# A change to a kernel

A Trainium2 kernel in raw Bass. Each change is traced through the code before it is run; then its result is given, and at the end why.

## The inputs

From the reference program:

~~~python
D_MODEL = 1024
BATCH = 1
SEQ = 512
DEPTH = 2
N_MIXERS = 2
NORM_EPS = 1e-6
GDN_K_HEADS = 8
GDN_V_HEADS = 16
GDN_HEAD_K = 128
GDN_HEAD_V = 128
GDN_CONV = 4
GDN_CHUNK = 64
GDN_QK = GDN_K_HEADS * GDN_HEAD_K
GDN_V = GDN_V_HEADS * GDN_HEAD_V
GDN_CONV_DIM = 2 * GDN_QK + GDN_V
GDN_PROJ = GDN_CONV_DIM + GDN_V + 2 * GDN_V_HEADS
SC_WIDTH = 2 * D_MODEL
SC_CONV = 3
SC_PROJ = 4 * SC_WIDTH
N_GDN_LAYERS = (DEPTH + 1) // 2
N_SC_LAYERS = DEPTH // 2
DEPTH_2 = 1
NSA_WIDTH = D_MODEL // 2
POOL_WIDTH = D_MODEL // 4
SGU_WIDTH = D_MODEL // 4
MIX_WIDTH = NSA_WIDTH + POOL_WIDTH + SGU_WIDTH
NSA_HEADS = 8
NSA_KV_GROUPS = 2
HEADS_PER_GROUP = NSA_HEADS // NSA_KV_GROUPS
HEAD_DIM = NSA_WIDTH // NSA_HEADS
KV_WIDTH = NSA_KV_GROUPS * HEAD_DIM
GATE_WIDTH = NSA_HEADS * 3
CMP_STRIDE = 16
CMP_LEN = 2 * CMP_STRIDE
CMP_HIDDEN = 2 * HEAD_DIM
SEL_BLOCK = 64
SEL_TOPK = 16
N_LOCAL_SEL = 2
SEL_RATIO = SEL_BLOCK // CMP_STRIDE
SEL_AGG = (1.0, 2.0, 2.0, 2.0, 1.0)
WINDOW = 512
def setup_inputs(seed=0):
    out = dict(first_inputs(seed))
    for name, value in second_inputs(seed + 1).items():
        if name != "x":
            out[name + "_2"] = value
    return out
def setup_inputs(seed=0):
    import zlib
    import numpy as np
    out = dict(_drawn_inputs(seed))
    spreads = {}
    factors = {'rel_bias_2': 3.515,
     'cmp_pos_2': 3.424,
     'cmp_b1_2': 41.045,
     'cmp_b2_2': 24.021,
     'sgu_norm_g_2': 2.728,
     'sgu_norm_b_2': 44.515,
     'conv_b_2': 8.0}
    for name, (base, spread) in spreads.items():
        noise = np.random.default_rng([zlib.crc32(name.encode()), seed]).standard_normal(out[name].shape)
        drawn = base * np.exp(spread * noise) if base else spread * noise
        out[name] = __import__('jax').numpy.asarray(drawn.astype(out[name].dtype))
    for name, factor in factors.items():
        out[name] = (out[name] * factor).astype(out[name].dtype)
    return out
~~~

## The kernel

This version passes the check below. Parts that the changes do not touch are left out, as marked.

~~~python
import itertools
import numpy as np
import concourse.bass as bass
from concourse import mybir
from contextlib import ExitStack
S = 512
D = 1024
P = 128
KD = D // P
NT = S // P
EPS = 1e-6
NEG = -1.0e30
KH, VH = 8, 16
# ... lines 14 to 30 left out
SLOT = 2048
def shape_constants():
    i = np.arange(P)
    row, col = i[:, None], i[None, :]
    parts = [np.eye(P), row <= col, np.where(row <= col, 0.0, NEG)]
# ... lines 36 to 54 left out
class Tally:
    def __init__(self, eng, sem):
        self.eng, self.sem, self.base, self.n = eng, sem, 0, 0
    def did(self, ins):
        ins.then_inc(self.sem, 1)
        self.n += 1
        return self.now()
# ... lines 62 to 67 left out
        self.base, self.n = self.start + i * per, 0
    def leave(self, times):
        assert self.n == self.per, (self.sem, self.n)
        self.base, self.n = self.start + times * self.per, 0
def build(nc, x, pre_norm_w, post_norm_w, gdn_w_in, gdn_conv_w, gdn_A_log, gdn_dt_bias, gdn_norm_w, gdn_w_out,
# ... lines 73 to 80 left out
    with ctx:
# ... lines 82 to 87 left out
        xT = sb("xT", P, KD, S)[:, :].rearrange("p (k s) -> p k s", k=KD)
        ring = sb("ring", P, 2, SLOT)[:, :].rearrange("p (r w) -> p r w", r=2)
        w_hi, w_lo = [sbr(n, 2 * SLOT).rearrange("p (r w) -> p r w", r=2) for n in ("w_hi", "w_lo")]
        h_hi, h_lo = [sbr(n, KD * S).rearrange("p (k s) -> p k s", k=KD) for n in ("h_hi", "h_lo")]
# ... lines 92 to 98 left out
        rs = sb("rs", P, S)
        sq = sb("sq", P, 2, S)[:, :].rearrange("p (r s) -> p r s", r=2)
# ... lines 101 to 104 left out
        ones = masks[:, 10, :]
        ARENA = 24160
        arena = sb("arena", P, ARENA)
        psum = [ctx.enter_context(nc.psum_tensor(f"bank{n}", [P, S], F32)) for n in range(8)]
# ... lines 109 to 123 left out
        PRE = [lambda k: cols[:, 4, k:k + 1], lambda k: cols[:, 4, 8 + k:9 + k],
               lambda k: cols[:, 4, 32 + k:33 + k], lambda k: cols[:, 4, 48 + k:49 + k], lambda k: cols[:, 4, 72 + k:73 + k]]
        POST = [lambda k: cols[:, 4, 16 + k:17 + k], lambda k: cols[:, 4, 24 + k:25 + k],
# ... lines 127 to 136 left out
        h_hi_ready = sem("h_hi_ready")
        ws_ready, ws_hi_ready = sem("ws_ready"), sem("ws_hi_ready")
        chunk_done = sem("chunk_done")
        act_out, dve_out = sem("act_out"), sem("dve_out")
        square_ready = sem("square_ready")
        square_used = sem("square_used")
        rms_ready = sem("rms_ready")
        h_ready = sem("h_ready")
        x_ready = sem("x_ready")
        act_step = sem("act_step")
# ... lines 147 to 211 left out
        y_T, _ = cut(VH * S, KD, S)
# ... lines 213 to 399 left out
        mem_v, at = cut(at, MT, D)
        mem_rows, at = cut(at, MT, D)
# ... lines 402 to 404 left out
        mem_junk = mem_T.rearrange("p k m -> p (k m)")[:, 0:D]
# ... lines 406 to 419 left out
        out_rows_sb, _ = cut(0, NT, D)
# ... lines 421 to 426 left out
        last_rows, _ = cut(NT * D, NT, D)
        row_sums, row_factors = small[:, 20:24], small[:, 24:28]
        x_bank = lambda n: psum[(0, 2)[n % 2]][:, :]
        y_bank = lambda n: psum[(1, 3, 6)[n % 3]][:, :]
# ... lines 431 to 436 stand in the diff
            (0, 0, gdn_conv_w[0].rearrange("t (c p) -> (t c) p", p=P), 128),
            (1, 0, sc_conv_w[0].rearrange("t (c p) -> (t c) p", p=P), 48),
# ... lines 439 to 446 left out
        for n, w in enumerate((mix_norm_pre_2, mix_norm_post_2, mem_norm_pre_2, mem_norm_kv_2, mem_norm_post_2,
# ... lines 448 to 458 left out
        def _(sp):
            st = {"n": 0}
            def slot_free(n):
                if n < 2:
                    return
                last = plan[n - 2]
                if last["kind"] == "split":
                    sp.wait_ge(split_ready, last["splits"])
                elif last["kind"] == "raw":
                    sp.wait_ge(chunk_done, last["read"])
                else:
                    sp.wait_ge(hid_done, 1 + (last["kind"] == "cmp1"))
# ... lines 471 to 480 left out
            wide = lambda n: (lambda r: r[:, 0:n * KD].rearrange("p (k c) -> p k c", k=KD))
# ... lines 482 to 614 left out
        def _(pe):
# ... lines 616 to 652 left out
            def chunk3(slot, c, at=None, release=False, tiles=range(KD), tile_wait=None):
                b = take_bank(at)
                product3(psum[b][:, :], lambda k: w_hi[:, slot, k * 256 + c:k * 256 + c + P],
                         lambda k: w_lo[:, slot, k * 256 + c:k * 256 + c + P],
                         lambda k: h_hi[:, k, :], lambda k: h_lo[:, k, :], release, tiles, tile_wait).then_inc(chunk_done, 1)
            def spare_chunk(slot, c, b, sums=False):
                product3(psum[b][:, :], lambda k: w_hi[:, slot, k * 256 + c:k * 256 + c + P],
                         lambda k: w_lo[:, slot, k * 256 + c:k * 256 + c + P],
                         lambda k: h_hi[:, k, :], lambda k: h_lo[:, k, :],
                         tile_wait=lambda k: norm_sum() if sums and k == KD // 2 else None).then_inc(chunk_done, 1)
                st["chunk"] += 1
            def rows3(t, w, n, c=0, b=None):
# ... lines 665 to 668 left out
                tok_t = slice(t * P, (t + 1) * P)
                product3(psum[b][:, 0:n], lambda k: h_hi[:, k, tok_t], lambda k: h_lo[:, k, tok_t],
                         lambda k: w[0](k)[:, c:c + n], lambda k: w[1](k)[:, c:c + n]).then_inc(chunk_done, 1)
            def norm_sum():
# ... lines 673 to 695 stand in the diff
                        later = [take_bank(None) for _ in range(2)]
                        slab1 = next_slab()
                        half_tile(slab1, later, 0)
                        continue
                    half_tile(slab1, later, k + (k > 4))
                    pe.wait_ge(h_ready, parts + k + 1)
                    low_products(slab, first, k)
                    if k == 4:
                        half_tile(slab1, later, 5)
                for n in range(KD + 1, 2 * KD):
                    half_tile(slab1, later, n)
                    if summed and n == 2 * KD - 2:
                        norm_sum()
            def half_tile(slab, banks, n):
                k, side = n // 2, n % 2
                b, w = banks[side], slice(k * 256 + P * side, k * 256 + P * side + P)
                pe.matmul(psum[b][:, :], w_hi[:, slab, w], h_hi[:, k, :], start=(k == 0), stop=False)
                pe.matmul(psum[b][:, :], w_hi[:, slab, w], h_lo[:, k, :], start=False, stop=False)
# ... lines 714 to 724 stand in the diff
                    mm = pe.matmul(psum[b][:, :], w_hi[:, slab, w], h_lo[:, k, :], start=False, stop=(k == KD - 1))
                    if k == KD - 1:
                        mm.then_inc(chunk_done, 1)
            def out_tile(tiles, a, pair, k, sides=(0, 1)):
                kt, last = min(KD, tiles - KD * a), (tiles - 1) // KD
                if k == 0 and sides[0] == 0:
                    st["slab"] = next_slab()
# ... lines 732 to 738 left out
                for side in sides:
                    o, w = psum[2 * pair + side][:, :], slice(k * 256 + P * side, k * 256 + P * side + P)
                    pe.matmul(o, w_hi[:, st["slab"], w], h_hi[:, k, :], start=(a == 0 and k == 0), stop=False)
                    pe.matmul(o, w_hi[:, st["slab"], w], h_lo[:, k, :], start=False, stop=False)
                    mm = pe.matmul(o, w_lo[:, st["slab"], w], h_hi[:, k, :], start=False, stop=(a == last and k == kt - 1))
                    if k == kt - 1:
                        mm.then_inc(chunk_done, 1)
                if pair == 3 and a < last and k < kt - 1:
# ... lines 747 to 749 left out
            def wide_out(tiles, summed=True):
                passes = (tiles + KD - 1) // KD
                for a in range(passes):
                    for pair in range(4):
                        for sides in ((0,), (1,)) if (a, pair) == (passes - 1, 3) else ((0, 1),):
# ... lines 755 to 761 stand in the diff
            pe.wait_ge(ident_in, 32)
            pe.transpose(psum[0][:, S - P:S - P + 16], par_rows[0:16, 4, :], ident[0:16, 0:16]).then_inc(turned, 1)
            pe.wait_ge(turned_used, 1)
# ... lines 765 to 772 left out
            def first_pair():
                slab = plan[0]["pair"]
                st["n"] += 1
                banks = [take_bank(None) for _ in range(2)]
                part = lambda w, n, k: w[:, slab, k * 256 + P * n:k * 256 + P * n + P]
                def high(n, k):
                    pe.matmul(psum[banks[n]][:, :], part(w_hi, n, k), h_hi[:, k, :], start=(k == 0), stop=False)
                    pe.matmul(psum[banks[n]][:, :], part(w_hi, n, k), h_lo[:, k, :], start=False, stop=False)
                pe.wait_ge(w_hi_ready, plan[0]["splits"])
                for k in range(KD):
                    pe.wait_ge(h_ready, k + 1)
# ... lines 784 to 789 left out
                for n in range(2):
                    for k in range(KD):
                        mm = pe.matmul(psum[banks[n]][:, :], part(w_lo, n, k), h_hi[:, k, :], start=False, stop=(k == KD - 1))
# ... lines 793 to 797 left out
            def token_logits():
                pe.wait_ge(ws_ready, 1)
                product3(psum[4][0:32, :], lambda k: ws_hi[:, k, :], lambda k: ws_lo[:, k, :],
                         lambda k: h_hi[:, k, :], lambda k: h_lo[:, k, :]).then_inc(ba_done, 1)
# ... lines 802 to 1014 left out
            def x_tiles_back(parts):
                for j, k in enumerate(parts):
# ... lines 1017 to 1026 left out
            for pair in range(4):
# ... lines 1028 to 1031 left out
                    x_tiles_back((4 * pair - 8, 4 * pair - 7))
                for sides in ((0,), (1,)) if pair == 3 else ((0, 1),):
                    for k in range(KD):
# ... lines 1035 to 1042 stand in the diff
                if n < 7:
                    spare_chunk(sc_slab, P * (n % 2), n, sums=(n == 4))
                else:
                    chunk3(sc_slab, P)
            sc_out_count = taken(plan[SC0 - 1]["end"])[1] - 1
            def sc_chunks(i, last=False):
                for n in range(8):
                    if n % 2 == 0:
                        pe.wait_ge(split_ready, plan[SC0]["splits"] + 4 * i + 4 + n // 2)
                    chunk3(n // 2 % 2, P * (n % 2), at=(sc_out_count + 8 * i + n + 5, n % 4), release=last and n == 7)
            for i in passes(pe, SC // 256 - 2):
                sc_chunks(i)
            sc_chunks(SC // 256 - 2, last=True)
# ... lines 1056 to 1058 left out
            slab = lambda pos, c: (lambda k: ring[:, pos, k * 256 + c:k * 256 + c + P])
            wide3 = lambda pos: [lambda k, w=w: w[:, pos, k * 256:k * 256 + 256] for w in (w_hi, w_lo)]
# ... lines 1061 to 1072 left out
            def pool_product(c):
                for f in range(2):
                    r = slice(64 * f, 64 * f + 64)
# ... lines 1076 to 1078 left out
            pe.wait_ge(*taken(plan[MIX0 - 1]["end"] - 1))
            for qi in range(NT):
                for h in range(ATT_H):
# ... lines 1082 to 1094 stand in the diff
            for t in range(1, NT):
                rows3(t, wide3(pos), 256, b=row_banks[t])
            pe.wait_ge(*taken(row_chunks))
# ... lines 1098 to 1107 left out
            product3(psum[b][0:24, :], lambda k: ws_hi[:, k, 0:24], lambda k: ws_lo[:, k, 0:24],
                     lambda k: h_hi[:, k, :], lambda k: h_lo[:, k, :]).then_inc(chunk_done, 1)
# ... lines 1110 to 1144 left out
            def value_rows(t):
                if t >= 2:
                    pe.wait_ge(act_out, v_rows_out + t - 2)
# ... lines 1148 to 1192 left out
            def pair_values(s, u):
# ... lines 1194 to 1197 left out
                if pair == 0:
                    pe.wait_ge(act_out, v_rows_out + NT - 1)
# ... lines 1200 to 1269 left out
            pe.wait_ge(h_ready, 32)
# ... lines 1271 to 1309 left out
                        chunk(lambda t: mem_v[:, t, HD * h + P * c:HD * h + P * c + P], MT, lambda t: mem_probT[:, 2 * (h % 2) + t, :], S)
            mem_slab = next_slab()
            chunk3(mem_slab, 0, tile_wait=lambda k: pe.wait_ge(*taken(head_chunk[k])))
# ... lines 1313 to 1321 stand in the diff
                    pe.wait_ge(split_ready, plan[FF1 + 2 + v]["splits"] + 2 * jj)
                    for s in range(2):
                        chunk3(v, P * s, at=(up_out_count + 4 * jj + 2 * v + s + 1, (FF0 + 2 * v + s) % 4), release=last and v + s == 2)
# ... lines 1325 to 1331 left out
            for jj in passes(pe, FK // 2 - 3):
                up_chunks(jj + 1)
            up_chunks(FK // 2 - 2, last=True)
# ... lines 1335 to 1341 stand in the diff
                for j in range(4):
                    mm = pe.transpose(x_bank(n)[:, j * P:(j + 1) * P], xT[:, 4 * (n // NT) + j, n % NT * P:(n % NT + 1) * P], ident)
                mm.then_inc(x_back_done, 1)
# ... lines 1345 to 1355 left out
            pe.wait_ge(square_used, base + KD - 1)
            for t in range(NT):
                pe.matmul(psum[5][:, t:t + 1], rs[:, t * P:(t + 1) * P], ones[:, 0:1], start=True, stop=True)
            pe.wait_ge(square_ready, base + KD)
            for t in range(NT):
                mm = pe.matmul(psum[4][:, t:t + 1], sq[:, (KD - 1) % 2, t * P:(t + 1) * P], ones[:, 0:1], start=True, stop=True)
# ... lines 1362 to 1366 left out
        def _(act):
            own = Tally(act, act_step)
            st = {"chunk": 0, "layer": 0, "used": 0}
            def logs_and_exps():
                act.preload_act_table_set("natural_log_exp_and_others")
            def split_hi(n, arrived=None, used=None, split=None):
# ... lines 1373 to 1379 left out
                act.activation(w_hi[:, plan[n]["pair"], :], ring[:, n % 2, :], ACT.Copy).then_inc(w_hi_ready, 1)
            def split_hi_half(n):
                act.wait_ge(slot_in[n % 2], plan[n]["arrived"])
                act.wait_ge(chunk_done, plan[n - 2]["end"] - 1)
                act.activation(side_of(w_hi[:, plan[n]["pair"], :], 0), side_of(ring[:, n % 2, :], 0), ACT.Copy).then_inc(w_hi_ready, 1)
            def inverse_rms(bank, out_, scale, done, tmp=None):
                own.did(act.activation(out_, bank, ACT.Ln, bias=eps, scale=scale))
# ... lines 1387 to 1396 stand in the diff
                    bank = psum[k if wide else n % 4][:, :]
                    if k % 2 == 0:
                        ahead(k // 2)
                    if k == KD - 2 and early is not None:
                        split_hi(early)
# ... lines 1402 to 1413 stand in the diff
                act.activation(h_hi[:, k, :], source, ACT.Copy).then_inc(out_hi, 1)
            def next_tiles(first, a, tiles, source, ready):
                for k in range(min(KD, tiles - KD * a)):
# ... lines 1417 to 1419 left out
                    else:
                        act.wait_ge(chunk_done, plan[first + 4 * a - 1]["end"])
                    out_high(k, source[:, KD * a + k, :], ready, KD * a + k + 1)
            def first_tiles(first, tiles, source, ready):
                for k in tiles:
                    if k < KD - 1:
                        st["used"] += 1
                        act.wait_ge(tile_used, st["used"])
                    else:
# ... lines 1429 to 1437 stand in the diff
                act.wait_ge(sum_done, st["layer"])
                inverse_rms(psum[7][:, :], rs[:, :], 1.0 / D, rms_ready)
            for m, row, src, n in sorted(par[:9], key=lambda p: p[0] != 4):
# ... lines 1441 to 1443 left out
            for t in range(NT):
                if t < NT - 1:
                    act.wait_ge(x_in[t], 16)
                    act.activation(x_scaled_rows[:, t, :], x_rows[:, t, :], ACT.Square, accum_out=ssq[:, 0, t:t + 1]).then_inc(x_summed, 1)
                act.wait_ge(x_summed, t + 1)
                own.did(act.activation(ssq[:, 1, t:t + 1], ssq[:, 0, t:t + 1], ACT.Ln, bias=eps, scale=1.0 / D))
                own.settle()
                act.activation(ssq[:, 1, t:t + 1], ssq[:, 1, t:t + 1], ACT.Exp, scale=-0.5).then_inc(x_rstd, 1)
            split_hi(0)
            act.wait_ge(turned_used, 1)
            for k in range(KD):
                act.wait_ge(x_turned, k + 1)
                act.activation(h_hi[:, k, :], psum[k][:, :], ACT.Copy, scale=PRE[0](k)).then_inc(h_hi_ready, 1)
# ... lines 1457 to 1460 left out
            for m, n in enumerate((128, 54, 88, 88, 88)):
# ... lines 1462 to 1494 left out
            def projected(g, n):
                c = st["chunk"]
                act.wait_ge(chunk_done, c + 1)
                if n < 8:
                    dst, channel_tile = conv_of(g, n)
                    act.activation(dst, psum[c % 4][:, :], ACT.Copy, scale=GCONV(TAPS - 1, channel_tile)).then_inc(act_out, 1)
                else:
                    if g == 0 and n == 8:
                        act.wait_ge(table_stored, 32)
                    act.activation(z_of(g, n - 8), psum[c % 4][:, :], ACT.Silu).then_inc(act_out, 1)
# ... lines 1505 to 1507 left out
            def table_copy(n):
                act.wait_ge(table_done, n + 1)
                act.activation(table[0:ATT_H, n // 2, 512 * (n % 2):512 * (n % 2) + 512], psum[6 + n % 2][0:ATT_H, :], ACT.Copy,
                               scale=(1.0, -1.0)[n // 2]).then_inc(table_out, 1)
# ... lines 1512 to 1538 left out
            def out_roots(g):
# ... lines 1540 to 1542 left out
                act.activation(ssq[:, 1, :], ssq[:, 1, :], ACT.Exp, scale=-0.5).then_inc(l2_rms, 1)
# ... lines 1544 to 1550 left out
            def query_sums(g, j):
                act.wait_ge(q_turned, 2 * g + j + 1)
                for t in range(NT):
                    rows = psum[2 + j][:, t * P:(t + 1) * P]
                    act.activation(rows, rows, ACT.Square, accum_out=square_sums(g)[:, 4 * j + t:4 * j + t + 1]).then_inc(q_summed, 1)
# ... lines 1556 to 1559 left out
            for g in range(GROUPS):
# ... lines 1561 to 1575 left out
                act.activation(roots, logs, ACT.Exp, scale=0.5).then_inc(key_logs, 1)
# ... lines 1577 to 1607 left out
                parts = (lambda v: v, lambda v: v.rearrange("p (t b c) -> p t b c", t=NT, b=2)[:, :, :, 0:32],
                         lambda v: v.rearrange("p (t c) -> p t c", t=NT)[:, :, 0:64])
                for lv in range(DEEP):
# ... lines 1611 to 1619 left out
                    for h in range(HG):
# ... lines 1621 to 1624 left out
                        act.activation(parts[lv](level_P(h))[lower_rows], parts[lv](psum[4 + h][:, :])[lower_rows], ACT.Copy,
                                       scale=-1.0).then_inc(p_ready, 1)
# ... lines 1627 to 1661 left out
            def x_tiles_back(c):
                for k in {3: range(4), 5: range(4, KD)}.get(c, ()):
                    act.wait_ge(x_back_done, k + 1)
                    act.activation(xT[:, k, :], psum[2 * (k // 4) + k % 2][:, :], ACT.Copy).then_inc(x_back, 1)
# ... lines 1666 to 1709 left out
            def out_of_bank(dst, func=ACT.Copy, scale=1.0, bank=None):
                c = st["chunk"]
                act.wait_ge(chunk_done, c + 1)
                act.activation(dst, psum[c % 4 if bank is None else bank][0:dst.shape[0], 0:dst.shape[1]], func, scale=scale).then_inc(act_out, 1)
# ... lines 1714 to 1751 left out
            act.activation(gate_T[0:24, :], gate_T[0:24, :], ACT.Exp, scale=-1.0).then_inc(gate_scaled, 1)
# ... lines 1753 to 1756 left out
            act.activation(small[:, 5:9], small[:, 5:9], ACT.Exp, scale=-0.5).then_inc(rstd_ready, 1)
# ... lines 1758 to 1769 left out
            def value_rows(t):
                act.wait_ge(chunk_done, st["chunk"] + 1)
                act.activation(att_v[:, t, :], psum[6 + t % 2][:, 0:256], ACT.Copy, scale=rs_col(t)).then_inc(act_out, 1)
# ... lines 1773 to 1778 left out
            def raise_head(s, p, f):
# ... lines 1780 to 1782 left out
                act.activation(e, e, ACT.Exp, bias=neg_max(m, f), scale=-1.0, accum_out=pair_sums(m)[:, f:f + 1]).then_inc(prob_ready, 1)
# ... lines 1784 to 1818 left out
            act.activation(small[:, 1:3], small[:, 1:3], ACT.Exp, scale=-0.5).then_inc(mem_rstd, 1)
            def mem_beside(k):
                if 3 <= k < 7:
                    for j in (2 * k - 6, 2 * k - 5):
                        act.wait_ge(mem_turned, j + 1)
                        act.activation(mem_T[:, j, :], psum[4 + j % 2][:, 0:MEM], ACT.Copy, scale=KVW(j)).then_inc(mem_turned_out, 1)
            def mem_keys(c):
                n = plan[MEM0 - 1]["end"] + c
                act.wait_ge(chunk_done, n + 1)
                act.activation(mem_k[:, c, :], psum[n % 4][:, 0:MEM], ACT.Copy).then_inc(act_out, 1)
            post_norm(2, beside=mem_beside, ahead=lambda pair: split_hi(XOUT + 2 + pair) if pair < 2 else None)
            def mem_between(k):
                if k in (0, 2, 3, 5, 6):
                    mem_keys((0, 2, 3, 5, 6).index(k))
                if k == 4:
                    act.wait_ge(q0_in, 16)
                    act.activation(w_hi[:, Q0["pair"], :], q0_slab, ACT.Copy).then_inc(w_hi_ready, 1)
# ... lines 1836 to 1843 left out
            def mem_values_out(n):
                c = value_chunk[n]
                act.wait_ge(chunk_done, c + 1)
                act.activation(mem_v[:, n % 2, n // 2 * 256:n // 2 * 256 + 256], psum[c % 4][:, 0:256], ACT.Copy).then_inc(act_out, 1)
# ... lines 1848 to 1850 left out
            for n in range(len(mem_units) + 4):
# ... lines 1852 to 1867 left out
                if n in head_out_at:
                    for k in (2 * head_out_at[n], 2 * head_out_at[n] + 1):
                        act.wait_ge(chunk_done, head_chunk[k] + 1)
                        act.activation(h_hi[:, k, :], psum[head_chunk[k] % 4][:, :], ACT.Copy).then_inc(out_hi, 1)
# ... lines 1872 to 1906 left out
            for k in range(KD):
# ... lines 1908 to 1911 left out
                if k < KD - 1:
                    act.activation(ff_y[:, k, :], psum[k][:, :], ACT.Copy, scale=POST[4](k)).then_inc(act_out, 1)
# ... lines 1914 to 1918 left out
            own.did(act.activation(row_factors, row_sums, ACT.Ln, bias=eps, scale=1.0 / D))
            own.settle()
            act.activation(row_factors, row_factors, ACT.Exp, scale=-0.5).then_inc(rms_ready, 1)
# ... lines 1922 to 1924 left out
        def _(dve):
            own = Tally(dve, dve_step)
            st = {"layer": 0, "hi": 0}
            def split_lo(n, count=None):
# ... lines 1929 to 1931 left out
                dve.tensor_tensor(w_lo[:, plan[n]["pair"], :], ring[:, n % 2, :], w_hi[:, plan[n]["pair"], :].bitcast(F32), ALU.subtract)\
                    .then_inc(split_ready, 1)
            def split_lo_halves(n):
                half = lambda v, side: side_of(v[:, plan[n]["pair"], :], side)
                raw = lambda side: side_of(ring[:, n % 2, :], side)
                dve.wait_ge(w_hi_ready, plan[n]["splits"])
                dve.tensor_tensor(half(w_lo, 0), raw(0), half(w_hi, 0).bitcast(F32), ALU.subtract)
                dve.wait_ge(chunk_done, plan[n - 2]["end"])
                own.did(dve.tensor_copy(half(w_hi, 1), raw(1)))
                own.settle()
                dve.wait_ge(split_ready, plan[n]["splits"] - 1)
                dve.tensor_tensor(half(w_lo, 1), raw(1), half(w_hi, 1).bitcast(F32), ALU.subtract).then_inc(split_ready, 1)
            def out_low(k, source, done=out_ready):
                st["hi"] += 1
                dve.wait_ge(out_hi, st["hi"])
                dve.tensor_tensor(h_lo[:, k, :], source, h_hi[:, k, :].bitcast(F32), ALU.subtract).then_inc(done, 1)
            def next_tiles(a, tiles, source):
# ... lines 1949 to 1956 stand in the diff
                    dve.wait_ge(square_ready, base + k + 1)
                    if k == 0:
                        dve.tensor_copy(rs[:, :], sq[:, 0, :]).then_inc(square_used, 1)
                    else:
                        dve.wait_ge(square_used, base + k)
                        dve.tensor_tensor(rs[:, :], rs[:, :], sq[:, k % 2, :], ALU.add).then_inc(square_used, 1)
                    beside(k)
            def post_norm(beside=lambda k: None, between=lambda k: None, ahead=lambda pair: None, second=None, third=None):
                layer = st["layer"]
# ... lines 1966 to 1985 stand in the diff
                    added(k)
                    between(k)
                low_part(KD - 1)
                dve.wait_ge(x_squared, 8 * layer + 8)
                for far in (1, 2, 4):
                    if far == 4 and third is not None:
                        split_lo(third)
                    for k in range(0, KD, 2 * far):
                        ins = dve.tensor_tensor(y_T[:, k, :], y_T[:, k, :], y_T[:, k + far, :], ALU.add)
                        if far < 4:
                            own.did(ins)
                    if far < 4:
                        own.settle()
# ... lines 1999 to 2005 stand in the diff
                    own.did(dve.tensor_scalar(dst, src, w, None, ALU.mult))
                else:
                    own.did(dve.tensor_scalar(dst, src, w, bias, ALU.mult, ALU.add))
                for s in range(1, taps):
                    own.settle()
                    ins = dve.scalar_tensor_tensor(out=dst[:, s:S], in0=src[:, 0:S - s], scalar=weight(taps - 1 - s),
                                                   in1=dst[:, s:S], op0=ALU.mult, op1=ALU.add)
# ... lines 2013 to 2028 left out
            dve.tensor_tensor_reduce(x_scaled_rows[:, NT - 1, :], x_rows[:, NT - 1, :], x_rows[:, NT - 1, :], 1.0, 0.0,
                                     ALU.mult, ALU.add, ssq[:, 0, NT - 1:NT]).then_inc(x_summed, 1)
# ... lines 2031 to 2033 left out
            for k in range(KD):
                dve.wait_ge(h_hi_ready, k + 1)
                dve.scalar_tensor_tensor(out=h_lo[:, k, :], in0=psum[k][:, :], scalar=PRE[0](k), in1=h_hi[:, k, :].bitcast(F32),
                                         op0=ALU.mult, op1=ALU.subtract).then_inc(h_ready, 1)
# ... lines 2038 to 2068 left out
            def token_columns():
# ... lines 2070 to 2076 left out
                dve.tensor_tensor(tmpA, tmpB, ln_beta, ALU.add).then_inc(tok_act, 1)
# ... lines 2078 to 2082 left out
            def convolved(g, n):
                dst, channel_tile = conv_of(g, n)
                src = psum[n % 4]
                dve.wait_ge(act_out, 12 * g + n + 1)
# ... lines 2087 to 2134 left out
            def gated_outs(g):
                dve.wait_ge(act_out, 12 * g + 12)
# ... lines 2137 to 2155 left out
            for g in range(GROUPS):
# ... lines 2157 to 2210 left out
                if ahead:
                    dve.wait_ge(h_ready, 8)
                    convolved(g + 1, 0)
                for c in range(NCH):
# ... lines 2215 to 2234 left out
                    for h in range(HG):
# ... lines 2236 to 2241 left out
                        if c < NCH - 1:
                            dve.scalar_tensor_tensor(out=state[:, h, :], in0=state[:, h, :], scalar=e_end[:, col:col + 1],
                                                     in1=psum[4 + h][:, P:2 * P], op0=ALU.mult, op1=ALU.add).then_inc(state_ready, 1)
                        dve.wait_ge(resid_ready, r0 + h + 1)
                        dve.tensor_tensor(v_T[:, h, i], v_T[:, h, i], psum[4 + h][:, 2 * P:3 * P], ALU.add).then_inc(scan_done, 1)
# ... lines 2247 to 2352 left out
            dve.tensor_reduce(var, sgu_t, AX.X, ALU.add).then_inc(var_ready, 1)
# ... lines 2354 to 2365 left out
            for shift, r0, c0 in ((1, 0, 0), (2, 64, 0), (4, 0, 1), (8, 64, 1)):
                parts = {(0, 0): [(0, P, 0, 2)], (64, 0): [(64, P, 0, 1), (0, P, 1, 2)], (0, 1): [(0, P, 1, 2)],
# ... lines 2368 to 2390 left out
            dve.tensor_tensor(sgu_v, sgu_v, sgu_gb[:, 1:2, :].to_broadcast([P, NT, 256]), ALU.add).then_inc(sgu_norm, 1)
# ... lines 2392 to 2467 left out
            def out_columns(n):
# ... lines 2469 to 2471 left out
                dve.tensor_tensor(h_lo[:, 0:4, i], psum[6 + n % 2][:, :].rearrange("p (c i) -> p c i", c=4),
                                  h_hi[:, 0:4, i].bitcast(F32), ALU.subtract).then_inc(attT_out, 1)
# ... lines 2474 to 2541 left out
            def pair_tiles(jj, last, early=None):
                for v in range(2):
                    for s in range(2):
# ... lines 2545 to 2549 left out
                        if last and (v, s) == (1, 1):
# ... lines 2551 to 2553 left out
                        dve.tensor_tensor(ff_raw[:, 2 * v + s, :], psum[4 + 2 * v + s if early is not None and jj == 1 and 2 * v + s < 3 else (FF0 + 2 * v + s) % 4][:, :], rs[:, :], ALU.mult).then_inc(dve_out, 1)
# ... lines 2555 to 2557 left out
                    if not last and early is None:
# ... lines 2559 to 2576 left out
            next_tiles(1, FK, ff_hid)
            for q in range(5, 9):
                split_lo(FOUT + q)
# ... lines 2580 to 2592 stand in the diff
                dve.scalar_tensor_tensor(out=piece(out_rows_sb, n), in0=y_bank(n), scalar=row_factors[:, n % NT:n % NT + 1],
                                         in1=piece(last_rows, n), op0=ALU.mult, op1=ALU.add).then_inc(final_dve, 1)
        @block.gpsimd
        def _(pool):
            def split_lo(n):
                pool.wait_ge(w_hi_ready, plan[n]["splits"])
                pool.wait_ge(split_ready, plan[n]["splits"] - 1)
                pool.tensor_tensor(w_lo[:, plan[n]["pair"], :], ring[:, n % 2, :], w_hi[:, plan[n]["pair"], :].bitcast(F32), ALU.subtract)\
                    .then_inc(split_ready, 1)
            pool.wait_ge(w_hi_ready, 1)
            pool.tensor_tensor(w_lo[:, plan[0]["pair"], :], ring[:, 0, :], w_hi[:, plan[0]["pair"], :].bitcast(F32), ALU.subtract)\
# ... lines 2604 to 2608 left out
            pool.wait_ge(h_hi_ready, KD)
# ... lines 2610 to 2659 left out
~~~

## The check

Each version is built for the chip and then run in the instruction-level simulator with its race detector on. The run must end, and the outputs must be finite and agree with the reference within bounds. A version can fail by a data race, a semaphore race, a deadlock, NaN or inf, wrong values, a read of memory that it has not written, or a refusal by the build. The simulator fills memory that was never written with NaN and refuses most reads of bytes that still belong to an earlier tile.

## Change 1, to the kernel above

~~~diff
--- before.py
+++ after.py
@@ -431,6 +431,13 @@
         piece = lambda rows, n: rows[:, n % NT, 512 * (n // NT):512 * (n // NT) + 512]
         assert all(plan[FF1 + v]["pair"] == v for v in range(2))
         square_sum = y_T[:, 0, :]
+        HALVED = (0, 1, 3)
+        halves, every = [slice(0, S // 2), slice(S // 2, S)], slice(0, S)
+        halved_before = lambda layer: sum(n < layer for n in HALVED)
+        squares_before = lambda layer: 8 * layer + halved_before(layer)
+        roots_before = lambda layer: 2 * layer + halved_before(layer)
+        units_of = lambda layer: ([(0, half) for half in halves] if layer in HALVED else [(0, every)]) + [(k, every) for k in range(1, KD)]
+        units_before = lambda layer: 8 * layer + halved_before(layer)
         rs_squared = sq[:, 0, :]
         rs_col = lambda t: small[:, 13 + t:14 + t]
         par = [
@@ -673,23 +680,37 @@
                 pe.wait_ge(squares_summed, st["layer"])
                 pe.matmul(psum[7][:, :], ones, square_sum, start=True, stop=True).then_inc(sum_done, 1)
             def out_sum(b=7):
-                base = 8 * st["layer"]
+                base = squares_before(st["layer"])
                 pe.wait_ge(square_used, base + KD - 1)
                 pe.matmul(psum[b][:, :], ones, rs[:, :], start=True, stop=False)
                 pe.wait_ge(square_ready, base + KD)
                 pe.matmul(psum[b][:, :], ones, sq[:, (KD - 1) % 2, :], start=False, stop=True).then_inc(square_used, 1)
                 st["layer"] += 1
+            def half_sums(*totals):
+                base = squares_before(st["layer"])
+                pe.wait_ge(square_used, base + KD - 1)
+                for n, (total, half) in enumerate(zip(totals, halves)):
+                    pe.matmul(psum[total][:, 0:S // 2], ones, rs[:, half], start=True, stop=False)
+                    pe.wait_ge(square_ready, base + KD + n)
+                    pe.matmul(psum[total][:, 0:S // 2], ones, sq[:, (KD - 1) % 2, half], start=False, stop=True).then_inc(square_used, 1)
+                st["layer"] += 1
             def keep_clock(bank, n):
                 for _ in range(n):
                     pe.matmul(R2(psum[bank][:, :]), ident_r, negmask_r.unsqueeze(1).to_broadcast([P, NT, P]), start=True, stop=True)
-            def first_four(parts, idle, summed=False):
+            def first_four(idle, summed=False):
                 pe.wait_ge(*taken(st["chunk"] - 4))
                 keep_clock(4, idle)
                 first = [take_bank(None) for _ in range(2)]
                 slab = next_slab()
+                parts, units = KD + 8 * (st["layer"] - 1), KD + units_before(st["layer"] - 1)
                 for k in range(KD):
-                    pe.wait_ge(h_hi_ready, parts + k + 1)
-                    high_products(slab, first, k)
+                    if k == 0:
+                        for n, half in enumerate(halves):
+                            pe.wait_ge(h_hi_ready, units + n + 1)
+                            high_products(slab, first, k, half)
+                    else:
+                        pe.wait_ge(h_hi_ready, units + k + 2)
+                        high_products(slab, first, k)
                     if k == 0:
                         pe.wait_ge(h_ready, parts + 1)
                         low_products(slab, first, 0)
@@ -714,11 +735,11 @@
                 mm = pe.matmul(psum[b][:, :], w_lo[:, slab, w], h_hi[:, k, :], start=False, stop=(k == KD - 1))
                 if k == KD - 1:
                     mm.then_inc(chunk_done, 1)
-            def high_products(slab, banks, k):
+            def high_products(slab, banks, k, i=every):
                 for side, b in enumerate(banks):
                     w = slice(k * 256 + P * side, k * 256 + P * side + P)
-                    pe.matmul(psum[b][:, :], w_hi[:, slab, w], h_hi[:, k, :], start=(k == 0), stop=False)
-                    pe.matmul(psum[b][:, :], w_lo[:, slab, w], h_hi[:, k, :], start=False, stop=False)
+                    pe.matmul(psum[b][:, i], w_hi[:, slab, w], h_hi[:, k, i], start=(k == 0 and i.start == 0), stop=False)
+                    pe.matmul(psum[b][:, i], w_lo[:, slab, w], h_hi[:, k, i], start=False, stop=False)
             def low_products(slab, banks, k):
                 for side, b in enumerate(banks):
                     w = slice(k * 256 + P * side, k * 256 + P * side + P)
@@ -755,7 +776,7 @@
                             for k in range(min(KD, tiles - KD * a)):
                                 out_tile(tiles, a, pair, k, sides)
                 if summed:
-                    out_sum(5)
+                    half_sums(5, 6)
             pe.wait_ge(eps_set, 3)
             for _ in range(4):
                 pe.matmul(psum[7][:, :], state[:, 0, :], state.rearrange("p h c -> p (h c)"), start=True, stop=True)
@@ -1035,8 +1056,8 @@
                         if pair >= 2 and k == KD // 2 and sides[0] == 0:
                             x_tiles_back((4 * pair - 6, 4 * pair - 5))
                         out_tile(VH, 1, pair, k, sides)
-            out_sum(5)
-            first_four(8, 14)
+            half_sums(5, 6)
+            first_four(6)
             for n in range(4, 8):
                 if n % 2 == 0:
                     sc_slab = next_slab()
@@ -1082,13 +1103,13 @@
                     c0, r = NC * (4 * qi + h % 4), slice(32 * (h // 4), 32 * (h // 4) + NC)
                     mm = pe.transpose(psum[6 + h // 4][:, c0:c0 + NC], prob_T[r, h % 4, qi * P:(qi + 1) * P], ident[r, r])
             mm.then_inc(turn_done, 2)
-            first_four(16, 8, summed=True)
+            first_four(0, summed=True)
             pe.wait_ge(turn_in, 48)
             pe.transpose(psum[4][:, 0:64], pos_rows[0:64, :], ident[0:64, 0:64]).then_inc(turn_done, 1)
             row_banks, row_chunks = (5, 7, None, None), st["chunk"]
             pos = next_slab()
             rows3(0, wide3(pos), 256, b=row_banks[0])
-            pe.wait_ge(rms_ready, 2 * st["layer"])
+            pe.wait_ge(rms_ready, roots_before(st["layer"]))
             for t in range(NT):
                 mm = pe.transpose(psum[6][:, t * P:(t + 1) * P], rs[:, t * P:(t + 1) * P], ident)
             mm.then_inc(rs_turned, 1)
@@ -1313,9 +1334,9 @@
             chunk3(mem_slab, P)
             for n in range(3):
                 pair3()
-            out_sum()
+            half_sums(7, 6)
             assert st["chunk"] == FF0 and st["n"] == FF1
-            first_four(32, 14)
+            first_four(6)
             up_out_count = taken(FF0)[1] - 1
             def up_chunks(jj, last=False):
                 for v in range(2):
@@ -1335,7 +1356,7 @@
             st["chunk"] += 2 * FK - 7
             st["n"] += FK - 2
             wide_out(FK, summed=False)
-            base = 8 * st["layer"]
+            base = squares_before(st["layer"])
             def x_rows_of(n):
                 if n >= 2:
                     pe.wait_ge(x_back, KD + n - 1)
@@ -1387,10 +1408,13 @@
                 own.settle()
                 act.activation(out_, out_, ACT.Exp, scale=-0.5).then_inc(done, 1)
             def square_tile(k, src):
-                n = 8 * st["layer"] + k
+                n = squares_before(st["layer"]) + k
                 if n >= 2:
                     act.wait_ge(square_used, n - 1)
                 act.activation(sq[:, k % 2, :], src, ACT.Square).then_inc(square_ready, 1)
+            def last_copy(layer):
+                act.activation(y_T[:, KD - 1, :], st["last"], ACT.Copy, scale=POST[layer](KD - 1)).then_inc(act_out, 1)
+                st["chunk"] += 1
             def post_norm(layer, early=None, y_T=y_T, beside=lambda k: None, ahead=lambda pair: None, wide=False):
                 for k in range(KD):
                     n = st["chunk"]
@@ -1402,12 +1426,24 @@
                     if k == KD - 1 and early is not None:
                         split_hi_half(early + 1)
                     act.wait_ge(chunk_done, n + 1)
+                    if k == KD - 1 and layer in HALVED:
+                        act.wait_ge(square_used, squares_before(layer) + k - 1)
+                        for half in halves:
+                            act.activation(sq[:, k % 2, half], bank[:, half], ACT.Square).then_inc(square_ready, 1)
+                        st["last"] = bank
+                        if layer == 1:
+                            last_copy(layer)
+                        st["layer"] += 1
+                        for half, total in zip(halves, (5, 6) if wide else (7, 6)):
+                            act.wait_ge(square_used, squares_before(layer) + k + 1 + (half.start > 0))
+                            inverse_rms(psum[total][:, 0:S // 2], rs[:, half], 1.0 / D, rms_ready)
+                        return
                     square_tile(k, bank)
                     act.activation(y_T[:, k, :], bank, ACT.Copy, scale=POST[layer](k)).then_inc(act_out, 1)
                     st["chunk"] += 1
                     beside(k)
                 st["layer"] += 1
-                act.wait_ge(square_used, 8 * st["layer"])
+                act.wait_ge(square_used, squares_before(st["layer"]))
                 inverse_rms(psum[5 if wide else 7][:, :], rs[:, :], 1.0 / D, rms_ready)
             def out_high(k, source, ready, n):
                 act.wait_ge(ready, n)
@@ -1429,9 +1465,13 @@
                         act.wait_ge(chunk_done, plan[first - 1]["end"])
                     out_high(k, source[:, k, :], ready, k + 1)
             def pre_norm(layer, between):
-                for k in range(KD):
-                    act.wait_ge(x_ready, 8 * layer - 8 + k + 1)
-                    act.activation(h_hi[:, k, :], xT[:, k, :], ACT.Copy, scale=PRE[layer](k)).then_inc(h_hi_ready, 1)
+                for u, (k, i) in enumerate(units_of(layer - 1)):
+                    act.wait_ge(x_ready, units_before(layer - 1) + u + 1)
+                    act.activation(h_hi[:, k, i], xT[:, k, i], ACT.Copy, scale=PRE[layer](k)).then_inc(h_hi_ready, 1)
+                    if i == halves[0]:
+                        continue
+                    if i == halves[1] and layer != 2:
+                        last_copy(layer - 1)
                     act.activation(y_T[:, k, :], xT[:, k, :], ACT.Square).then_inc(x_squared, 1)
                     between(k)
             def norm_rms():
@@ -1949,8 +1989,8 @@
                 for k in range(min(KD, tiles - KD * a)):
                     out_low(k, source[:, KD * a + k, :])
             def sum_squares(ahead, beside=lambda k: None):
-                base = 8 * st["layer"]
-                dve.wait_ge(h_ready, base + 8)
+                base = squares_before(st["layer"])
+                dve.wait_ge(h_ready, KD + 8 * st["layer"])
                 for k in range(KD - 1):
                     if k % 2 == 0:
                         ahead(k // 2)
@@ -1966,20 +2006,21 @@
                 sum_squares(ahead, beside)
                 if second is not None:
                     split_lo_halves(second)
-                dve.wait_ge(rms_ready, 2 * layer + 1)
                 if layer == 0:
                     dve.wait_ge(x_back, KD)
-                def scaled(k):
-                    own.did(dve.tensor_tensor(y_T[:, k, :], y_T[:, k, :], rs[:, :], ALU.mult))
-                def added(k):
+                def scaled(k, i=every):
+                    own.did(dve.tensor_tensor(y_T[:, k, i], y_T[:, k, i], rs[:, i], ALU.mult))
+                def added(k, i=every):
                     own.settle()
-                    dve.tensor_tensor(xT[:, k, :], xT[:, k, :], y_T[:, k, :], ALU.add).then_inc(x_ready, 1)
+                    dve.tensor_tensor(xT[:, k, i], xT[:, k, i], y_T[:, k, i], ALU.add).then_inc(x_ready, 1)
                 def low_part(k):
-                    dve.wait_ge(h_hi_ready, 8 * layer + 8 + k + 1)
+                    dve.wait_ge(h_hi_ready, KD + units_before(layer) + len(units_of(layer)) - KD + k + 1)
                     dve.scalar_tensor_tensor(out=h_lo[:, k, :], in0=xT[:, k, :], scalar=PRE[layer + 1](k), in1=h_hi[:, k, :].bitcast(F32),
                                              op0=ALU.mult, op1=ALU.subtract).then_inc(h_ready, 1)
-                scaled(0)
-                added(0)
+                for n, (k, i) in enumerate(units_of(layer)[:-(KD - 1)]):
+                    dve.wait_ge(rms_ready, roots_before(layer) + n + 1)
+                    scaled(k, i)
+                    added(k, i)
                 for k in range(1, KD):
                     scaled(k)
                     low_part(k - 1)
@@ -1999,7 +2040,7 @@
                 ins.then_inc(squares_summed, 1)
                 st["layer"] += 1
             def norm_ready():
-                dve.wait_ge(rms_ready, 2 * st["layer"])
+                dve.wait_ge(rms_ready, roots_before(st["layer"]))
             def conv(dst, src, taps, weight, bias=None):
                 w = weight(taps - 1)
                 if bias is None:
@@ -2580,13 +2621,13 @@
             next_tiles(2, FK, ff_hid)
             split_lo(FOUT + 9)
             sum_squares(lambda pair: split_lo(FOUT + 10 + pair) if pair < 2 else None)
-            dve.wait_ge(square_ready, 8 * st["layer"] + KD)
+            dve.wait_ge(square_ready, squares_before(st["layer"]) + KD)
             dve.tensor_scalar(ff_y[:, KD - 1, :], psum[KD - 1][:, :], POST[4](KD - 1), None, ALU.mult).then_inc(final_dve, 1)
             dve.wait_ge(sum_done, 5)
             own.did(dve.tensor_copy(row_sums, psum[5][:, 0:NT]))
             own.settle()
             dve.tensor_tensor(row_sums, psum[4][:, 0:NT], row_sums, ALU.add).then_inc(squares_summed, 1)
-            dve.wait_ge(rms_ready, 2 * st["layer"] + 1)
+            dve.wait_ge(rms_ready, roots_before(st["layer"]) + 1)
             for n in range(2 * NT):
                 dve.wait_ge(x_back, KD + n + 1)
                 dve.wait_ge(final_done, n + 1)
~~~

### Trace

1. The hunks in order.
- Helpers: `HALVED = (0, 1, 3)`, `halves`, and the counters `squares_before`, `roots_before`, `units_of`, `units_before`.
- PE: `out_sum` gets a new base. `half_sums` is added and writes two PSUM banks, columns 0:256 each. `first_four` waits by halves. `high_products` takes a column slice.
- `wide_out` and the layer 0 call now use banks 5 and 6, where bank 5 alone was used. The layer 3 call uses 7 and 6. The `keep_clock` counts shrink.
- PE: the `rms_ready` wait before the `rs` transposes and the last `base` are recounted.
- ACT: `square_tile`, `last_copy` and `post_norm` change to a halved last tile and two roots. `pre_norm` goes by units.
- DVE: `sum_squares`, `post_norm`, `norm_ready` and the tail waits are recounted.

2. Counts of `square_ready` and `square_used`. Layer 0 is halved, so ACT makes 7 tile squares and 2 half squares, 9 in all. DVE increments `square_used` 7 times and `half_sums` twice, also 9. `squares_before` gives 0, 9, 18, 26, 35 for layers 0 to 4, and layer 2 adds 8. In `half_sums` of layer 0 the waits are `square_used` 7, then `square_ready` 8 and 9. ACT waits for `square_used` 8 and 9 before the two roots. These agree.

3. Counts of `rms_ready`. A halved layer gives two roots for the output norm and one from `norm_rms`, so 3; layer 2 gives 2. `roots_before` gives 0, 3, 6, 8, 11. DVE waits for 1 and 2 in layer 0, and `norm_ready`, with the layer already raised, waits for 3. Correct.

4. Counts of `x_ready` and `h_hi_ready`. `units_of(0)` has 9 entries. `low_part(0)` in layer 0 waits for 8+0+9-8+0+1 = 10, the count after both halves of tile 0 (8 from the start, plus 2). `low_part(7)` waits for 17, the last unit. `first_four` has `units = 8`, waits for 9 and 10, then `units + k + 2` = 11 for k = 1. Layer 2 has 8 units, and `low_part(0)` waits for 8+18+0+1 = 27. These hold.

5. Does the split first tile lose its accumulation? For side 0, `start` is true only for k = 0 in columns 0:256. The Trainium skill's PSUM page says such a matmul clears the written bits over the whole bank for the quadrants written. The second half then finds clear bits and overwrites, and its `w_lo` product adds. The other bank is treated the same way. The values are right.

6. Is `y_T[:, 7, :]` written before DVE scales it? In layers 0 and 3 `last_copy` runs in `pre_norm` after the second half's `h_hi` copy and before the `h_hi` copy of tile 1. DVE reaches `scaled(7)` after `low_part(5)`, which waited for tile 5's `h_hi_ready`, later on ACT's strict FIFO. Ordered. In layer 1 `last_copy` runs in `post_norm` straight after the half squares.

7. Does ACT overwrite `rs` while PE still sums it? The first root writes `rs[:, 0:256]` after `square_used` base+8, which is the increment on PE's first-half pair. PE's second pair reads `rs[:, 256:512]`. The second root waits for base+9. The columns are disjoint, so this closes.

8. Is bank 6 free when `half_sums(5, 6)` writes it? In a wide layer tile 6 sits in bank 6, and ACT squares it, then copies it. The first matmul on bank 6 is issued after the wait for `square_ready` base+8, which is the first half square of tile 7, behind that copy. Bank 5's copy lies before tile 6's square, covered by `square_used` base+7. Both are free.

9. Who writes bank 6 after the sum, in layer 0? `half_sums(5, 6)` is followed by `first_four(6)`: `keep_clock(4, 6)` writes bank 4. `spare_chunk` with n = 6 writes bank 6 only after PE has waited for layer 1's `h_hi` tiles, which ACT makes after both roots. Safe.

10. The same question in layer 1. `wide_out` ends with `half_sums(5, 6)`. The next printed PE lines are `pe.wait_ge(*taken(plan[MIX0 - 1]["end"] - 1))` and a loop of `pe.transpose(psum[6 + h // 4][:, c0:c0 + NC], ...)`. For qi = 0, h = 0, `c0 = 0`, so the write lands in bank 6 at column 0, inside the second-half sum's columns 0:256. The hunk and the listing leave no line between the wait and these transposes.

11. Does that wait cover ACT's read of the sum? It asks for the release of the last chunk of layer 1, which is `last_copy`'s `act_out`. For `layer == 1` ACT's order is: two half squares, `last_copy(layer)`, wait for `square_used` base+8, Ln of bank 5, settle, Exp, wait for base+9, Ln of bank 6. The wait is met two roots before the Ln that reads bank 6. The old code kept its only sum in bank 5, which the transposes into 6 and 7 never touched.

12. Could another wait stand between? The first printed wait on the roots is `rms_ready` `roots_before(st["layer"])`, after `first_four`, and `first_four` with its `h_hi_ready` waits also comes after the transposes. Lines 1056 to 1058, 1061 to 1072 and 1076 to 1078 are left out. The `wide_out` call must lie among them, and a wait for the new second root would need a changed line, which the diff does not have. So PE's transposes write bank 6 while ACT may still be to read, or be reading, `psum[6][:, 0:256]`. The PSUM page also makes TensorE writing and ScalarE reading one bank and quadrant at once a collision.

13. Layer 3 with `half_sums(7, 6)`: `first_four(6)` then uses bank 4 and the rotating banks 0 to 3. The held last tile is released through `act_out` before its bank comes round as the fourth chunk. No conflict is visible.

14. Weighing. The counts, halves and delayed copies hold. The unordered pair in layer 1, PE's transposes into bank 6 against ACT's Ln of the second-half sum, exists on every schedule. If the transposes run first the values would also be wrong, but the race detector should report the pair first. The forecast is a data race on PSUM bank 6; the remaining doubt is a left-out line.

Verdict before the run: it fails with a data race (chance of passing: 8 in 100).

### Result

The version failed with a data race.

~~~text
PsumBankConflict: PSUM bank conflict (core 0): Activation READ(bank6) and the earlier PE WRITE(bank6) both use PSUM bank 6, partitions 0-31, and nothing orders them: the earlier instruction is PE instruction #5392 and engine Activation is only synchronized with PE instructions through #5380.
Prior Instruction I-5648 :  PE Matmult out=[dt.float32@bank6_set+217:[[512, 128], [1, 31]]] in=[dt.float32@masks_set:[[1408, 31], [1, 31]], dt.float32@arena_set+19675:[[24160, 31], [1, 128]]] start_tensor_calc=True stop_tensor_calc=True is_transpose=True tile_size=(32, 128) tile_position=(0, 0) 
Current Instruction I-10526 : ACT Activation wait:S[square_used]>=18 out=[dt.float32@rs_set+256:[[512, 128], [1, 256]]] in=[dt.float32@bank6_set:[[512, 128], [1, 256]], dt.float32@small_set:[[64, 128], [1, 1]], 0.0009765625, 0] func=ActivationFunctionType.Ln  update:S[act_step]++1
~~~

## Trying a fix

Steps 10 to 12 found this fault. The Activation read is layer 1's second root, `square_used` 9+9 = 18 into `rs` from column 256. The PE write is the transpose for qi = 1, h = 3: `c0` = 31·7 = 217. PE #5392 is the twelfth transpose after #5380. A repair can take another bank or a wait; bank 4 delays nothing.

~~~diff
--- before.py
+++ after.py
@@ -777,5 +777,5 @@
                                 out_tile(tiles, a, pair, k, sides)
                 if summed:
-                    half_sums(5, 6)
+                    half_sums(5, 4)
             pe.wait_ge(eps_set, 3)
             for _ in range(4):
@@ -1435,5 +1435,5 @@
                             last_copy(layer)
                         st["layer"] += 1
-                        for half, total in zip(halves, (5, 6) if wide else (7, 6)):
+                        for half, total in zip(halves, (5, 4 if layer == 1 else 6) if wide else (7, 6)):
                             act.wait_ge(square_used, squares_before(layer) + k + 1 + (half.start > 0))
                             inverse_rms(psum[total][:, 0:S // 2], rs[:, half], 1.0 / D, rms_ready)
~~~

Tile 4 leaves bank 4 before the half square that PE awaits. The transposes touch banks 6 and 7, `keep_clock(4, 0)` issues nothing, and the next printed write to bank 4 follows `first_four`, whose `h_hi_ready` waits come after both roots. Layer 0 keeps bank 6, because its clock matmuls use bank 4. No count changes. The remaining risk is a left-out user of bank 4, or a fault in layer 3 that this one hid; a pass is likely. Chance of passing: 87 in 100.

The patched version passed the check.

The pass confirms that moving layer 1's second-half sum to bank 4 cures the fault: in layer 1 no printed line writes that bank between the sum and its root. The patch adds no wait and gives up nothing of the change. The run settles bank 4's left-out users in the simulator only, since the patched version was not run on a chip. Layer 3's use of bank 6 passed in the same run and needed no mending.

## Why change 1 failed

A wait for the release of a chunk's bank does not cover a read of a sum in another bank that ACT makes after that release. The message's rule asks for order between two engines' uses of one PSUM bank in the same partitions. Before the change the only sum lay in bank 5, which these transposes never write.

By the Trainium skill's PSUM page a chip can be harmed: a TensorE write and a ScalarE read of one bank and quadrant at the same time collide, and the sum may be overwritten.

The trace in hindsight. The forecast was right, and by the true cause. Steps 10 and 11 decided it, with step 12 excluding a later root wait. Step 11 is false in one detail: "The wait is met two roots before the Ln that reads bank 6"; only one root, Ln and Exp of bank 5, lies between `last_copy` and that Ln. The recounted totals in steps 2 to 4 hold. Steps 11 and 12 rested on `taken`, whose body is left out, and on unseen lines before the transposes; the message settles that nothing there orders the pair. The pass of the patched version supports the bank reasoning of steps 9 and 13, in the simulator only.

To carry over. When a sum is split over a second PSUM bank, find the next access to that bank by an engine other than the sum's reader, in each layer that uses it, and check that it is ordered after the last read of the new sum, not merely after the release of the last chunk.
